# A change to a kernel

A Trainium2 kernel in Tile. Each change is traced through the code before it is run; then its result is given, and at the end why.

## The inputs

From the reference program:

~~~python
D_MODEL = 1024
BATCH = 1
SEQ = 512
DEPTH = 2
DEC_BATCH = 8
DEC_SEQ = 4
PAST_LEN = 4096
PAGE_SIZE = 128
N_MEM = 256
EPS = 1e-6
N_BRANCH = 3
BRANCH_W = D_MODEL // 2
POOL_WINDOWS = (2, 4, 8, 16)
POOL_GROUPS = len(POOL_WINDOWS)
POOL_GW = BRANCH_W // POOL_GROUPS
POOL_BUF = max(POOL_WINDOWS) - 1
DN_HEADS = 4
DN_HD = BRANCH_W // DN_HEADS
DN_CONV = 4
DN_CHUNK = 64
XA_HEADS = 4
XA_HD = BRANCH_W // XA_HEADS
PEER_HEADS = 8
PEER_NKEYS = 128
PEER_N = PEER_NKEYS * PEER_NKEYS
PEER_QD = 256
PEER_HALF = PEER_QD // 2
PEER_TOPK = 16
PEER_BLOCK = 128
OFF_POOL = 0
OFF_Q = OFF_POOL + BRANCH_W
OFF_Z = OFF_Q + 3 * BRANCH_W
OFF_BETA = OFF_Z + BRANCH_W
OFF_ALPHA = OFF_BETA + DN_HEADS
OFF_XQ = OFF_ALPHA + DN_HEADS
OFF_GATE = OFF_XQ + BRANCH_W
IN_COLS = OFF_GATE + N_BRANCH * D_MODEL
kernel_name = 'hybrid_pool_delta_peer_step'
~~~

The reference program's inputs, by name, type and shape:

~~~text
x_prompt: float32 [1, 512, 1024]
x_sample: float32 [8, 4, 1024]
state_pool: float32 [2, 8, 15, 512]
state_conv: float32 [2, 8, 3, 1536]
state_delta: float32 [2, 8, 4, 128, 128]
cache_mem_k: float32 [2, 8, 256, 4, 128]
cache_mem_v: float32 [2, 8, 256, 4, 128]
mem_prompt: float32 [1, 256, 1024]
g_mix: float32 [2, 1024]
w_in: float32 [2, 1024, 6152]
w_conv: float32 [2, 4, 1536]
a_log: float32 [2, 4]
dt_bias: float32 [2, 4]
g_dn_out: float32 [2, 128]
w_pool_grp: float32 [2, 4, 128, 128]
pool_scale: float32 [2, 512]
g_mem: float32 [2, 1024]
w_mem_kv: float32 [2, 1024, 1024]
w_branch: float32 [2, 3, 512, 1024]
w_o: float32 [2, 1024, 1024]
g_ffn: float32 [2, 1024]
w_peer_q: float32 [2, 1024, 2048]
peer_subkeys: float32 [2, 8, 2, 128, 128]
peer_u: float32 [2, 16384, 1024]
peer_v: float32 [2, 16384, 1024]
g_final: float32 [1024]
~~~

## The kernel

This version passes the check below. Parts that the changes do not touch are left out, as marked.

~~~python
import math
from contextlib import ExitStack
import numpy as np
import concourse.bass as bass
import concourse.tile as tile
from concourse import mybir
F32 = mybir.dt.float32
F32R = mybir.dt.float32r
F16 = mybir.dt.float16
U32 = mybir.dt.uint32
AF = mybir.ActivationFunctionType
OP = mybir.AluOpType
AX = mybir.AxisListType
P = 128
L = 2
D = 1024
NK = D // P
TP = 512
TS = 32
N = TP + TS
HN = N // 2
NB = 8
DT_ = 4
BW = 512
H = 4
HD = 128
NMEM = 256
EPS = 1e-6
WINS = (2, 4, 8, 16)
CHUNK = 64
PH = 8
NKEY = 128
TOPK = 16
LEVELS = (1, 2, 4, 8, 16, 32)
# ... lines 35 to 37 left out
NEG = -1e30
# ... lines 39 to 43 left out
OHT = 8
# ... lines 45 to 48 left out
KJ = KEEP * GA
GR = 4
APRE = 96
ROWPRE = 120
ROWSTEP = 2.5
RDONE = 6
PRE = 8
XAT = 20
LASTRUNS = ((2, 0), (1, 0), (2, 1), (0, 0), (1, 1), (0, 1))
LASTORDER = (2, 1, 0)
HERE0 = 2
HEREN = 2
# ... lines 61 to 67 stand in the diff
        self.tc, self.nc, self.a, self.es = tc, tc.nc, a, es
        self.dbg = dbg
        self.build()
    def show(self, name, ap):
        if self.dbg is not None and name in self.dbg:
            self.nc.sync.dma_start(self.a["dbg_" + name], ap)
    def pool(self, name, es=None, **kw):
        kw.setdefault("bufs", 1)
        if kw.get("space") is None:
            kw["reuse_waits"] = "tile"
        return (es or self.es).enter_context(self.tc.tile_pool(name=name, **kw))
    def split(self, hi, lo, src):
        self.nc.scalar.copy(hi, src)
        self.nc.vector.tensor_sub(lo, src, hi.bitcast(F32))
    def weights(self, src, n=1024, wr=None):
        nc = self.nc
        if wr is None:
# ... lines 85 to 90 left out
    def mm3(self, outs, wh, wl, xs, nk):
        nc = self.nc
        q = 0
        for k in range(nk):
            for w, part in ((wh, 0), (wh, 1), (wl, 0)):
                for o, x in zip(outs, xs):
                    nc.tensor.matmul(o, w[:, k * P:(k + 1) * P], x[part][:, k], start=(q == 0), stop=(q == 3 * nk - 1))
                q += 1
    @staticmethod
# ... lines 100 to 105 left out
    def rsqrt(self, pool, v, shape, np_=P):
# ... lines 107 to 110 left out
        if shape[1] == 1:
            nc.vector.scalar_tensor_tensor(t, v, y, y, op0=OP.mult, op1=OP.mult)
# ... lines 113 to 115 left out
        nc.vector.tensor_scalar(t, t, -0.5, 1.5, op0=OP.mult, op1=OP.add)
        nc.vector.tensor_mul(y, y, t)
        return y
    def rms(self, pool, xs, np_, junk):
# ... lines 120 to 123 left out
        for q, x in enumerate(xs):
# ... lines 125 to 128 left out
        nc.vector.tensor_scalar(v, ss[:, 0:1], 1.0 / D, EPS, op0=OP.mult, op1=OP.add)
        if n == 2:
            nc.vector.scalar_tensor_tensor(v, ss[:, 1:2], 1.0 / D, v, op0=OP.mult, op1=OP.add)
        return self.rsqrt(pool, v, [P, 1], np_)
    def rownorm(self, pool, xs, np_, g, h=None):
        if h is None:
# ... lines 135 to 143 left out
    def to_feat(self, h, np_, which, put):
        for s in range(2):
            pt = self.bank(which).rearrange("p (k t) -> p k t", k=4)[:, :, :np_]
# ... lines 147 to 157 left out
        ps = self.mm.tile([P, 2, 512], F32, name="mm")
# ... lines 159 to 161 left out
    def two(ap):
        return ap.rearrange("p (s t) -> p s t", s=2)
    def bank(self, which=0):
        if which == 2:
            self.turn ^= 1
            which = self.turn
        return self.banks[which].tile([P, 512], F32, name="sm")
    def build(self):
# ... lines 170 to 178 left out
        self.ident = kc[:, 0:P]
        self.sel = kc[:, P:]
        self.ones = cp.tile([P, 1], F32, name="ones")
        nc.vector.memset(self.ones, 1.0)
        self.vec = cp.tile([P, L, C_ALL], F32, name="vec")
        self.io = cp.tile([P, P, 2], F16, name="io")
        self.io16 = cp.tile([P, TOPK], F16, name="io16")
        self.rows = cp.tile([P, 2, 8], F16, name="rows")
# ... lines 187 to 189 left out
        self.kd = [self.dp.tile([P, H, NMEM], F32, name=f"kd{l}") for l in range(L)]
# ... lines 191 to 228 left out
    def mixer(self, l):
        nc, a = self.nc, self.a
        with ExitStack() as es:
            mx = self.pool("mx", es)
            self.cm = mx.tile([P, M_ALL, P], F32, name="cm")
            nc.sync.dma_start(self.cm, a["cmat"])
            new_br = lambda: (mx.tile([P, 4, N], F32R, name="brh"), mx.tile([P, 4, N], F32R, name="brl"))
            self.cols = mx.tile([P, 10, 17], F32, name="cols")
            self.rs = mx.tile([P, 34], F32, name="rs")
            self.qkv = mx.tile([P, 12, N], F32, name="qkv")
# ... lines 239 to 241 left out
            with ExitStack() as es2:
                at, cv, pp = (self.pool(n, es2) for n in ("at", "cv", "pp"))
# ... lines 244 to 246 left out
            with ExitStack() as es2:
                self.sgp = self.pool("sgp", es2, side="right")
                es3 = ExitStack()
                dl = self.pool("dl", es3)
# ... lines 251 to 277 left out
    def out_proj(self, l, pool, sink):
        nc = self.nc
        for grp in ((2, 3, 4), (0, 1)):
            ps = {}
            for i in grp:
                if i == 2:
                    ps[i] = [self.bank(1) for _ in range(2)]
# ... lines 285 to 287 left out
            for k in range(NK):
                wh, wl = self.weights(self.a["w_o"][l, k])
                for i in grp:
                    np_ = TILE[i]
                    c = slice(i * P, i * P + np_)
                    for q, (m, w) in enumerate(((self.mh, wh), (self.mh, wl), (self.ml, wh))):
# ... lines 294 to 304 left out
    def gate(self, l, n, dt):
        pg = self.inproj(l, CT_GATE + n * 8 + dt)
        sg = self.sgp.tile([P, N], F32, name="sg", bufs=2)
        self.nc.scalar.activation(self.two(sg), pg[:, :, :HN], AF.Sigmoid)
        return sg
    def branch(self, l, n, br, first, gates=None, done=None):
        nc = self.nc
        for dt in range(NK):
            if gates is None:
# ... lines 314 to 318 left out
            pb = self.mm.tile([P, 2, 512], F32, name="mm")
            self.mmh(pb, wh, wl, *br, 4)
            if first:
                nc.vector.tensor_mul(self.two(self.merged[:, dt]), pb[:, :, :HN], self.two(sg))
            else:
                nc.vector.tensor_mul(self.two(sg), pb[:, :, :HN], self.two(sg))
                nc.vector.tensor_add(self.merged[:, dt], self.merged[:, dt], sg)
            if done is not None:
                done(dt)
    def conv_part(self, l, cv):
        nc, a = self.nc, self.a
        vec = self.vec[:, l]
# ... lines 331 to 337 left out
        nc.sync.dma_start(wb, a["w_ba"][l])
        self.split(wbh, wbl, wb)
        ba = cv.tile([P, 2, 17], F32, name="ba")
        pw = self.mm.tile([P, 2, 512], F32, name="mm")[0:8]
        q = 0
        for k in range(NK):
            for x, w in ((self.hh, wbh), (self.hh, wbl), (self.hl, wbh)):
                for s in range(2):
                    nc.tensor.matmul(pw[:, s, :HN], w[:, k], x[:, k, s * HN:(s + 1) * HN],
                                     start=(q == 0), stop=(q == 3 * NK - 1))
                q += 1
# ... lines 349 to 360 stand in the diff
        for ct in list(range(CT_K, CT_V)) + list(range(0, CT_K)) + list(range(CT_V, CT_POOL)):
            ps = self.inproj(l, ct)
            cx = cv.tile([P, 3 + N], F32, name="cx", bufs=2)
            nc.gpsimd.memset(cx[:, 0:3], 0.0)
            nc.scalar.copy(self.two(cx[:, 3:3 + N]), ps[:, :, :HN])
            cs = cv.tile([P, NB, 7], F32, name="cs", bufs=2)
            nc.gpsimd.tensor_copy(cs[:, :, 0:3], st[:, ct])
            nc.gpsimd.tensor_copy(cs[:, :, 3:7], cx[:, 3 + TP:3 + N].rearrange("p (b t) -> p b t", b=NB))
            nc.gpsimd.tensor_copy(np_[:, ct], cx[:, TP:TP + 3])
            nc.gpsimd.tensor_copy(ns[:, ct], cs[:, :, 4:7])
            y = cv.tile([P, N], F32, name="cy", bufs=2)
            for dst, src in ((y[:, :TP], lambda j: cx[:, j:j + TP]),
                             (y[:, TP:].rearrange("p (b t) -> p b t", b=NB), lambda j: cs[:, :, j:j + DT_])):
                for j in range(4):
                    w = vec[:, C_CONV + ct * 4 + j:C_CONV + ct * 4 + j + 1]
                    if j == 0:
                        nc.vector.tensor_scalar(dst, src(0), w, None, op0=OP.mult)
                    else:
                        nc.vector.scalar_tensor_tensor(dst, src(j), w, dst, op0=OP.mult, op1=OP.add)
            nc.scalar.activation(self.qkv[:, ct], y, AF.Silu)
# ... lines 381 to 390 stand in the diff
        nc.vector.tensor_scalar(v, psq[:, :34], EPS, None, op0=OP.add)
        y = self.rsqrt(cv, v, [P, 34])
        nc.vector.tensor_copy(self.rs, y)
        nc.vector.tensor_scalar(self.rs[:, 0:16], y[:, 0:16], HD ** -0.5, None, op0=OP.mult)
        nc.vector.tensor_scalar(self.rs[:, 32:33], y[:, 32:33], HD ** -0.5, None, op0=OP.mult)
        nc.sync.dma_start(a["nconv_p"][l], np_)
        nc.sync.dma_start(a["nconv_s"][l], ns)
    def gates_small(self, l, cv, ba, vec):
        nc = self.nc
        c = self.cols
        t = [cv.tile([P, 17], F32, name=f"gs{i}") for i in range(5)]
        x, e, s, s2, p = t
        nc.scalar.activation(c[:, 0], ba[:, 0], AF.Sigmoid)
        nc.vector.tensor_add(x, ba[:, 1], vec[:, C_DTB:C_DTB + 17])
        nc.vector.scalar_tensor_tensor(e, x, -1.0, x, op0=OP.mult, op1=OP.max)
        nc.scalar.activation(e, e, AF.Exp, scale=-1.0)
        nc.vector.tensor_scalar(s, e, 2.0, None, op0=OP.add)
# ... lines 408 to 410 left out
        nc.vector.tensor_scalar(p, s2, 1.0 / 15, None, op0=OP.mult)
        for d in (13, 11, 9, 7, 5, 3):
            nc.vector.scalar_tensor_tensor(p, p, 1.0 / d, s2, op0=OP.add, op1=OP.mult)
        nc.vector.scalar_tensor_tensor(p, p, 1.0, s, op0=OP.add, op1=OP.mult)
        nc.vector.tensor_scalar(x, x, 0.0, None, op0=OP.max)
        nc.vector.scalar_tensor_tensor(x, p, 2.0, x, op0=OP.mult, op1=OP.add)
        nc.scalar.activation(e, vec[:, C_ALOG:C_ALOG + 17], AF.Exp)
        nc.vector.scalar_tensor_tensor(c[:, 1], x, -1.0, e, op0=OP.mult, op1=OP.mult)
        pc = self.bank()
        cm = self.cm
        for o, (m64, m4) in ((0, (M_T64, M_T4)), (17, (M_B64, M_B4))):
            nc.tensor.matmul(pc[:, o:o + 16], cm[:, m64], c[:, 1, 0:16], start=True, stop=True)
            nc.tensor.matmul(pc[:, o + 16:o + 17], cm[:, m4], c[:, 1, 16:17], start=True, stop=True)
        nc.vector.tensor_copy(c[:, 2:4].rearrange("p a b -> p (a b)"), pc[:, :34])
        nc.scalar.activation(c[:, 4], c[:, 2], AF.Exp)
        nc.vector.tensor_sub(c[:, 5], c[:, 3], c[:, 2])
        nc.scalar.activation(c[:, 5], c[:, 5], AF.Exp)
        nc.vector.tensor_mul(c[:, 6], c[:, 0], c[:, 4])
    def mem_feats(self, mp, l, mem):
# ... lines 430 to 434 left out
        for i in range(2):
            h = mp.tile([P, D], F32, name="m_h", bufs=2)
            if l == 0:
                r = mp.tile([P, 1], F32, name=f"m_r{i}")
                self.nc.vector.tensor_copy(r, self.rms(mp, [mem[i]], P, h))
                self.mem_r.append(r)
            self.scaled(h, [mem[i]], self.mem_r[i], g, P)
            c = slice(i * P, (i + 1) * P)
            self.to_feat(h, P, 0, lambda k, pt: self.split(mh[:, k:k + 4, c], ml[:, k:k + 4, c], pt))
        return mh, ml
    def mem_kv(self, mp, l, feats):
# ... lines 446 to 448 left out
        for ct in range(4):
            wh, wl = self.weights(a["w_mk"][l, ct])
            ps = self.bank()
            self.mm3([ps[:, :NMEM]], wh, wl, [(mh, ml)], NK)
            nc.scalar.copy(kT[:, ct], ps[:, :NMEM])
        nc.sync.dma_start(a["memk"][l], kT)
        nc.sync.dma_start(self.kd[l], kT)
        vm = mp.tile([P, 2, BW], F32, name="vm_", bufs=2)
        ps = [self.bank() for _ in range(2)]
        for k2 in range(NK // 2):
            wh, wl = self.weights(a["w_mv"][l, k2])
            for kk in range(2):
                k = k2 * 2 + kk
                for q, (x, w) in enumerate(((mh, wh), (mh, wl), (ml, wh))):
                    for i in range(2):
                        nc.tensor.matmul(ps[i], x[:, k, i * P:(i + 1) * P], w[:, kk * BW:(kk + 1) * BW],
                                         start=(k == 0 and q == 0), stop=(k == NK - 1 and q == 2))
        for i in range(2):
# ... lines 467 to 581 stand in the diff
        ss = dl.tile([P, 4], F32, name="f_ss", bufs=2)[:, :nh]
        sq = dl.tile([P, P], F32, name="f_sq", bufs=2)
        for h in range(nh):
            nc.scalar.activation(sq, po[:, h], AF.Square, accum_out=ss[:, h:h + 1])
        v = dl.tile([P, 4], F32, name="f_v", bufs=2)[:, :nh]
        nc.vector.tensor_scalar(v, ss, 1.0 / HD, EPS, op0=OP.mult, op1=OP.add)
        r = self.rsqrt(dl, v, [P, nh])
        on = po
        for h in range(nh):
            nc.vector.tensor_scalar(on[:, h], po[:, h], r[:, h:h + 1], None, op0=OP.mult)
        pt = self.bank(1)
# ... lines 593 to 646 stand in the diff
        def state(h):
            S0 = dl.tile([P, NB, P], F32, name="S0", bufs=2)
            nc.sync.dma_start(S0, a["state_delta"][l, :, h * NB:(h + 1) * NB])
            return S0
# ... lines 651 to 660 stand in the diff
                S0 = state(g // NB)
            nc.tensor.matmul(ps[:, g], S0[:, g % NB], wq[:, g], start=True, stop=True)
# ... lines 663 to 669 stand in the diff
        vn = dl.tile([P, P], F32, name="s_vn")
# ... lines 671 to 682 stand in the diff
            if c % 2 == 0:
                S0 = state(h)
            p = self.bank(1).rearrange("p (b e) -> p b e", b=4)
            for j in range(4):
                b = (c % 2) * 4 + j
                nc.tensor.matmul(p[:, j], kdm[h * 32:(h + 1) * 32, b], vn[h * 32:(h + 1) * 32], start=True, stop=True)
# ... lines 689 to 695 stand in the diff
    def pool_part(self, l, pp, ypool):
        nc, a = self.nc, self.a
        vec = self.vec[:, l]
        st = pp.tile([P, 4, NB, 15], F32, name="p_st")
        nc.sync.dma_start(st, a["state_pool"][l])
        wg = pp.tile([P, 4, P], F32, name="p_wg")
        nc.sync.dma_start(wg, a["w_pool"][l])
        np_ = pp.tile([P, 4, 15], F32, name="p_np")
        ns = pp.tile([P, 4, NB, 15], F32, name="p_ns")
        ramp = pp.tile([P, 16], F32, name="p_ramp")
        nc.vector.tensor_scalar(ramp, self.io[:, 0:16, 0], 1.0, None, op0=OP.add)
        nc.vector.reciprocal(ramp, ramp)
        E = 15
        for ct in range(4):
            win = WINS[ct]
            ps = self.inproj(l, CT_POOL + ct)
            ex = pp.tile([P, E + N], F32, name="p_ex", bufs=2)
            nc.gpsimd.memset(ex[:, 0:E], 0.0)
            nc.scalar.copy(self.two(ex[:, E:E + N]), ps[:, :, :HN])
            es_ = pp.tile([P, NB, E + DT_], F32, name="p_es", bufs=2)
            nc.gpsimd.tensor_copy(es_[:, :, 0:E], st[:, ct])
            nc.gpsimd.tensor_copy(es_[:, :, E:], ex[:, E + TP:].rearrange("p (b t) -> p b t", b=NB))
            nc.gpsimd.tensor_copy(np_[:, ct], ex[:, TP:TP + E])
            nc.gpsimd.tensor_copy(ns[:, ct], es_[:, :, DT_:])
            cur, cur_s, step, lo = ex, es_, 1, 0
            while step < win:
                nx = pp.tile([P, E + TP], F32, name="p_sum", bufs=2)
                nxs = pp.tile([P, NB, E + DT_], F32, name="p_sums", bufs=2)
                lo += step
                nc.vector.tensor_add(nx[:, lo:E + TP], cur[:, lo:E + TP], cur[:, lo - step:E + TP - step])
                nc.vector.tensor_add(nxs[:, :, lo:], cur_s[:, :, lo:], cur_s[:, :, lo - step:E + DT_ - step])
# ... lines 727 to 729 left out
            nc.vector.scalar_tensor_tensor(d[:, r:TP], cur[:, E + r:E + TP], 1.0 / win, ex[:, E + r:E + TP],
                                           op0=OP.mult, op1=OP.subtract)
            nc.vector.tensor_mul(d[:, :r], cur[:, E:E + r], ramp[:, :r])
            nc.vector.tensor_sub(d[:, :r], d[:, :r], ex[:, E:E + r])
            nc.vector.scalar_tensor_tensor(d[:, TP:].rearrange("p (b t) -> p b t", b=NB), cur_s[:, :, E:],
                                           1.0 / win, es_[:, :, E:], op0=OP.mult, op1=OP.subtract)
            yp = pp.tile([P, N], F32, name="p_y")
            for s in range(2):
                pm = self.bank()[:, :HN]
                c = slice(s * HN, (s + 1) * HN)
                nc.tensor.matmul(pm, wg[:, ct], d[:, c], start=True, stop=True)
                nc.scalar.activation(yp[:, c], pm, AF.Copy, scale=vec[:, C_PSC + ct:C_PSC + ct + 1])
            nc.sync.dma_start(ypool[:, ct], yp)
        nc.sync.dma_start(a["npool_p"][l], np_)
        nc.sync.dma_start(a["npool_s"][l], ns)
    def softmax_rows(self, at, ps, nh):
        nc = self.nc
        sc = HD ** -0.5
        mx = at.tile([P, 2], F32, name="a_mx", bufs=2)[:, :nh]
        nc.vector.tensor_reduce(mx, ps, axis=AX.X, op=OP.max)
        nc.vector.tensor_scalar(mx, mx, -sc, None, op0=OP.mult)
        p = at.tile([P, 2, NMEM], F32, name="a_p", bufs=2)[:, :nh]
        sums = at.tile([P, 2], F32, name="a_sum", bufs=2)[:, :nh]
        for j in range(nh):
            nc.scalar.activation(p[:, j], ps[:, j], AF.Exp, bias=mx[:, j:j + 1], scale=sc,
                                 accum_out=sums[:, j:j + 1])
        nc.vector.reciprocal(sums, sums)
        for j in range(nh):
            nc.vector.tensor_scalar(p[:, j], p[:, j], sums[:, j:j + 1], None, op0=OP.mult)
        return p
    def attention(self, l, at, br):
        nc, a = self.nc, self.a
        brh, brl = br
        self.kT = at.tile([P, H, NMEM], F32, name="kT")
        self.vm = at.tile([P, 2, BW], F32, name="vm")
        nc.sync.dma_start(self.kT, self.kd[l])
# ... lines 766 to 770 left out
        for i in range(4):
            pts = []
            for hp in range(2):
# ... lines 774 to 778 left out
                pt = self.bank(1).rearrange("p (h m) -> p h m", h=4)
# ... lines 780 to 785 left out
            po = self.bank(1).rearrange("p (h t) -> p h t", h=4)
# ... lines 787 to 792 left out
        ps = self.bank(1)
# ... lines 794 to 803 left out
        pt = self.bank(1)
# ... lines 805 to 808 left out
        po = self.bank(1)
        pm = at.tile([P, H, 2, NB, TS], F32, name="a_pm")
# ... lines 811 to 823 left out
        pt = self.bank(1)
# ... lines 825 to 866 left out
    def peer(self, l):
# ... lines 868 to 874 left out
        with ExitStack() as es:
# ... lines 876 to 931 left out
            fn = self.pool("fn", es)
# ... lines 933 to 936 left out
            with ExitStack() as es2:
                dv, dn = self.pool("dv", es2), self.pool("dn", es2)
                po = [self.mm.tile([P, 2, 512], F32, name="mm") for _ in range(2)]
                po = [[p[:, 0], p[:, 1]] for p in po] + [[self.bank(1) for _ in range(2)]]
# ... lines 941 to 943 left out
                at = {-(-(o + 1) * (ng - 1) // len(rest)): q for o, q in enumerate(rest)}
# ... lines 945 to 1045 left out
    def gather(self, l, gp, acc, last):
        nc, a = self.nc, self.a
        h2t = []
        for t in range(2):
            h2t.append(gp.tile([P, D], F32, name=f"h2t{t}"))
# ... lines 1051 to 1064 left out
        rows = []
# ... lines 1066 to 1148 left out
    def second_stage(self, sp, val, idx, out):
# ... lines 1150 to 1152 left out
        def tl(name, shape, dt, bufs=1):
            return sp.tile([P, NX] + shape, dt, name=name, bufs=bufs)[:, :nb]
# ... lines 1155 to 1187 left out
        both = tl("oh", [TOPK, TOPK], F16)
# ... lines 1189 to 1200 left out
        sh = [P, nb, TOPK, TOPK]
# ... lines 1202 to 1214 left out
    def make_g(self, l, sp, gd, i, F):
# ... lines 1216 to 1219 left out
        gl = sp.tile([P, P], F16, name="glT")
# ... lines 1221 to 1227 left out
        for c in range(0, P, OHT):
            if c % ST == 0:
                stage = sp.tile([P, P, ST], F32, name="stage", bufs=2)
            sh = [P, OHT // 2, P, 2]
            def row(t):
                return t[:, c:c + OHT].rearrange("p (b t) -> p b t", t=2)[:, :, None, :].to_broadcast(sh)
            keys = self.io[:, None, :, :].to_broadcast(sh)
            p_, q_, qh, ql = (sp.tile(sh, F16, name=n, bufs=2) for n in ("ohp", "ohq", "ohh", "ohl"))
            nc.vector.tensor_tensor(p_, keys, row(i1), op=OP.is_equal)
            nc.vector.tensor_tensor(q_, keys, row(i2), op=OP.is_equal)
            nc.vector.tensor_tensor(qh, q_, row(gh), op=OP.mult)
            nc.vector.tensor_tensor(ql, q_, row(gl), op=OP.mult)
            self.spend(dve=2.9)
            for b in range(0, OHT, 4):
                ps = self.bank(2).rearrange("p (t j) -> p t j", t=4)
                for t in range(4):
                    w, half = (b + t) // 2, t % 2
                    nc.tensor.matmul(ps[:, t], p_[:, w, :, half], qh[:, w, :, half], start=True, stop=False)
                    nc.tensor.matmul(ps[:, t], p_[:, w, :, half], ql[:, w, :, half], start=False, stop=True)
# ... lines 1247 to 1255 left out
def _layout(inp):
    f = {k: np.asarray(v) for k, v in inp.items()}
    o = {}
    def cols(w):
        w = np.asarray(w)
        lead = w.shape[:-2]
        r, c = w.shape[-2:]
        w = w.reshape(*lead, r // P, P, c // P, P)
        n = len(lead)
        w = w.transpose(*range(n), n + 2, n + 1, n, n + 3)
        return np.ascontiguousarray(w).reshape(*lead, c // P, P, (r // P) * P)
    x = np.concatenate([f["x_prompt"].reshape(TP, D), f["x_sample"].reshape(TS, D)], 0)
    o["x"] = np.zeros((5, P, D), np.float32)
    o["x"].reshape(5 * P, D)[:N] = x
# ... lines 1270 to 1274 left out
    for off, n in ((512, 1536), (0, 512), (2048, 512), (2568, 512), (3080, 3072)):
        order.append(w[:, :, off:off + n])
    o["w_in"] = cols(np.concatenate(order, -1))
    o["w_ba"] = np.ascontiguousarray(w[:, :, 2560:2568].reshape(L, NK, P, 8).transpose(0, 2, 1, 3))
    o["w_mk"] = cols(f["w_mem_kv"][:, :, :BW])
    o["w_mv"] = np.ascontiguousarray(
        f["w_mem_kv"][:, :, BW:].reshape(L, NK // 2, 2, P, BW).transpose(0, 1, 3, 2, 4)).reshape(L, NK // 2, P, 2 * BW)
    o["w_branch"] = cols(f["w_branch"])
    o["w_o"] = np.ascontiguousarray(f["w_o"].reshape(L, NK, P, D))
    o["w_pq"] = cols(f["w_peer_q"])
    o["w_pool"] = np.ascontiguousarray(f["w_pool_grp"].transpose(0, 2, 1, 3))
    o["subk"] = np.ascontiguousarray(f["peer_subkeys"].transpose(0, 4, 1, 2, 3).reshape(L, P, 16, NKEY))
    u = f["peer_u"].reshape(L, P, P, NK, P)
    o["u"] = np.ascontiguousarray(u.transpose(0, 2, 4, 3, 1)).reshape(L, P, P, NK * P)
    o["v"] = f["peer_v"]
    o["u_rows"] = f["peer_u"]
    o["state_pool"] = np.ascontiguousarray(f["state_pool"].reshape(L, NB, 15, 4, P).transpose(0, 4, 3, 1, 2))
    o["state_conv"] = np.ascontiguousarray(f["state_conv"].reshape(L, NB, 3, 12, P).transpose(0, 4, 3, 1, 2))
    o["state_delta"] = np.ascontiguousarray(f["state_delta"].transpose(0, 3, 2, 1, 4)).reshape(L, P, 32, P)
    o["cache_k"] = np.ascontiguousarray(f["cache_mem_k"].transpose(0, 4, 3, 1, 2))
    cv = f["cache_mem_v"].reshape(L, NB, 2, P, H, HD)
    o["cache_v"] = np.ascontiguousarray(cv.transpose(0, 3, 4, 1, 2, 5)).reshape(L, P, H, NB, NMEM)
    o["mem"] = f["mem_prompt"].reshape(2, P, D)
    def feat(v):
        return v.reshape(-1, P).T
    vec = []
    for l in range(L):
        parts = [feat(f["pool_scale"][l]), feat(f["g_dn_out"][l]),
# ... lines 1303 to 1321 stand in the diff
    own = (np.arange(2 * P)[None, :] // TS == np.arange(2 * P)[None, :] % TS // DT_) & (i[:, None] >= 0)
    m[M_OWN], m[M_OWN + 1] = own[:, :P], own[:, P:]
    o["cmat"] = np.ascontiguousarray(m.transpose(1, 0, 2))
    o["iota_t"] = np.ascontiguousarray(np.broadcast_to(i[None, :, None], (P, P, 2)).astype(np.float16))
    o["iota16"] = np.ascontiguousarray(np.broadcast_to(np.arange(TOPK)[None, :], (P, TOPK)).astype(np.float16))
    n = np.array([TOPK // (r + 1) for r in range(8)])
    o["rows"] = np.ascontiguousarray(np.broadcast_to(np.stack([np.cumsum(n), n])[None], (P, 2, 8)).astype(np.float16))
    return o
_OUTS = {
    "y": (5, P, D), "npool_p": (L, P, 4, 15), "nconv_p": (L, P, 12, 3), "ndelta_p": (L, P, H, P),
    "memk": (L, P, H, NMEM), "memv": (L, P, 2, BW), "npool_s": (L, P, 4, NB, 15),
    "nconv_s": (L, P, 12, NB, 3), "ndelta_s": (L, P, 32, P),
}
def _unlayout(r):
    y = np.asarray(r["y"]).reshape(5 * P, D)[:N]
    c = np.ascontiguousarray
    return (
        c(y[:TP].reshape(1, TP, D)), c(y[TP:].reshape(NB, DT_, D)),
        c(r["npool_p"].transpose(0, 3, 2, 1).reshape(L, 1, 15, BW)),
        c(r["nconv_p"].transpose(0, 3, 2, 1).reshape(L, 1, 3, 3 * BW)),
        c(r["ndelta_p"].transpose(0, 2, 1, 3).reshape(L, 1, H, HD, HD)),
        c(r["memk"].transpose(0, 3, 2, 1).reshape(L, 1, NMEM, H, HD)),
        c(r["memv"].transpose(0, 2, 1, 3).reshape(L, 1, NMEM, H, HD)),
        c(r["npool_s"].transpose(0, 3, 4, 2, 1).reshape(L, NB, 15, BW)),
        c(r["nconv_s"].transpose(0, 3, 4, 2, 1).reshape(L, NB, 3, 3 * BW)),
        c(r["ndelta_s"].reshape(L, P, H, NB, P).transpose(0, 3, 2, 1, 4)),
    )
def kernel(**inputs):
# ... lines 1350 to 1359 left out
    return _unlayout({k: np.asarray(r.results[0][k]) for k in _OUTS})
~~~

## The check

Each version is built for the chip and then run in the instruction-level simulator with its race detector on. The run must end, and the outputs must be finite and agree with the reference within bounds. A version can fail by a data race, a semaphore race, a deadlock, NaN or inf, wrong values, a read of memory that it has not written, or a refusal by the build. The simulator fills memory that was never written with NaN and refuses most reads of bytes that still belong to an earlier tile. Tile gives a tile its slot at its first write; tiles of one tag take their slots in the order in which the code first writes them, while other ready work may be reordered; a deadlock over slots is found when the kernel is built.

## Change 1, to the kernel above

~~~diff
--- before.py
+++ after.py
@@ -61,7 +61,9 @@
 CT_Q, CT_K, CT_V, CT_POOL, CT_Z, CT_XQ, CT_GATE = 0, 4, 8, 12, 16, 20, 24
 C_PSC, C_GDN, C_CONV, C_ALOG, C_DTB = 0, 4, 5, 53, 70
 C_ALL = 87
-M_T64, M_B64, M_N64, M_T4, M_B4, M_N4, M_LV, M_BM, M_OWN, M_ALL = 0, 1, 2, 3, 4, 5, 6, 12, 13, 15
+M_T64, M_B64, M_T4, M_B4, M_N4, M_LV, M_BM, M_OWN, M_PAIR, M_ALL = 0, 1, 2, 3, 4, 5, 7, 8, 10, 14
+Q_N, Q_I, Q_LV = 0, 1, 2
+HALVES = ((0, CHUNK), (CHUNK, P))
 K_ALL = P + TS
 class Body:
     def __init__(self, tc, a, es, dbg=None):
@@ -349,12 +351,14 @@
         bt = cv.tile([P, N], F32, name="bt")[0:8]
         nc.scalar.copy(self.two(bt), pw[:, :, :HN])
         pb = self.bank()
-        for i in range(4):
-            nc.tensor.transpose(pb[:, i * 8:(i + 1) * 8], bt[:, i * P:(i + 1) * P], self.ident[0:8, 0:8])
+        for i in range(TP // CHUNK):
+            for r, (lo, hi) in enumerate(HALVES):
+                nc.tensor.matmul(pb[lo:hi, i * 4:(i + 1) * 4], bt[:, i * CHUNK:(i + 1) * CHUNK], self.ident[0:8, r:8:2],
+                                 start=True, stop=True)
         for h in range(H):
             nc.tensor.matmul(pb[h * 32:(h + 1) * 32, 32:34], bt[:, TP:N], self.ident[0:8, h:8:4], start=True, stop=True)
-        nc.vector.tensor_copy(ba[:, :, 0:16].rearrange("p s (i h) -> p i s h", h=H),
-                              pb[:, 0:32].rearrange("p (i s h) -> p i s h", s=2, h=H))
+        nc.vector.tensor_copy(ba[:, :, 0:16].rearrange("p s (i h) -> p i s h", h=2),
+                              pb[:, 0:32].rearrange("p (i s h) -> p i s h", s=2, h=2))
         nc.vector.tensor_copy(ba[:, :, 16], pb[:, 32:34])
         self.gates_small(l, cv, ba, vec)
         psq = self.bank()
@@ -381,10 +385,12 @@
             if ct < CT_V:
                 sq = cv.tile([P, N], F32, name="csq", bufs=2)
                 nc.scalar.activation(sq, self.qkv[:, ct], AF.Square)
-                for i in range(4):
-                    nc.tensor.matmul(psq[:, ct * 4 + i:ct * 4 + i + 1], sq[:, i * P:(i + 1) * P], self.ones,
+                h, s = ct % 4, ct // 4
+                lo, hi = HALVES[h % 2]
+                for i in range(TP // CHUNK):
+                    o = s * 16 + i * 2 + h // 2
+                    nc.tensor.matmul(psq[lo:hi, o:o + 1], sq[:, i * CHUNK:(i + 1) * CHUNK], self.ones,
                                      start=True, stop=True)
-                h, s = ct % 4, ct // 4
                 nc.tensor.matmul(psq[h * 32:(h + 1) * 32, 32 + s:33 + s], sq[:, TP:N], self.ones,
                                  start=True, stop=True)
         v = cv.tile([P, 34], F32, name="c_v")
@@ -467,115 +473,166 @@
             nc.scalar.copy(vm[:, i], ps[i])
         nc.sync.dma_start(a["memv"][l], vm)
         nc.sync.dma_start(self.vd[l], vm)
-    def delta_prep(self, g, dl, kraw, qraw, vraw, nh):
+    @staticmethod
+    def by_head(t):
+        return t.rearrange("p (c q) (r t) -> p c (q r) t", c=2, r=2)
+    @staticmethod
+    def by_chunk(x):
+        return x.rearrange("p h (c t) -> p c h t", c=2)
+    def pairs_of(self, fn):
+        for b in range(4):
+            for lo, hi in HALVES:
+                fn(b, lo, hi)
+    def delta_prep(self, g, dl, kraw, qraw, vraw):
         nc, cm = self.nc, self.cm
         c0 = g * 4
-        w = nh * P
-        sh = [P, nh, P]
-        smp = nh == 1
-        lev = LEVELS[:2] if smp else LEVELS
+        pm = cm[:, M_PAIR:].rearrange("p a b -> p (a b)").rearrange("p (a b) -> p a b", b=CHUNK)
+        def full():
+            return self.bank().rearrange("p (b t) -> p b t", b=4)
+        def half():
+            return self.bank()[:, :4 * CHUNK].rearrange("p (b t) -> p b t", b=4)
+        def col(j):
+            return self.cols[:, j, c0:c0 + 4, None].to_broadcast([P, 4, P])
+        def tl(name, bufs=1):
+            return dl.tile([P, 4, P], F32, name=name, bufs=bufs)
+        def th(name, bufs=1):
+            return dl.tile([P, 4, CHUNK], F32, name=name, bufs=bufs)
+        def mask(i):
+            return pm[:, i:i + 1].to_broadcast([P, 4, CHUNK])
+        def rows(x):
+            p = full()
+            for b in range(4):
+                nc.tensor.transpose(p[:, b], x[:, b:b + 1].to_broadcast([P, P]), self.ident)
+            return p
+        def product(w, x):
+            p = half()
+            self.pairs_of(lambda b, lo, hi: nc.tensor.matmul(p[lo:hi, b], w[lo:hi, b], x(b, lo, hi),
+                                                             start=True, stop=True))
+            return p
+        k, q, kb, qg = tl("d_k"), tl("d_q"), tl("d_x"), tl("d_qg", 2)
+        nc.vector.tensor_mul(self.by_head(k), self.by_chunk(kraw), self.by_head(rows(self.rs[:, 16 + c0:20 + c0])))
+        nc.vector.tensor_mul(kb, k, rows(self.cols[:, 0, c0:c0 + 4]))
+        nc.vector.tensor_mul(self.by_head(q), self.by_chunk(qraw), self.by_head(rows(self.rs[:, c0:c0 + 4])))
+        pg = full()
+        for b in range(4):
+            nc.tensor.matmul(pg[:, b], self.cols[:, 1, c0 + b:c0 + b + 1].to_broadcast([P, P]), cm[:, M_T64],
+                             start=True, stop=True)
+        egr = tl("d_egr")
+        nc.scalar.activation(egr, pg, AF.Exp)
+        gl = dl.tile([P, 2, H], F32, name="d_gl", bufs=2)
+        nc.gpsimd.tensor_copy(gl, self.by_head(egr)[:, :, :, CHUNK - 1])
+        nc.vector.tensor_mul(qg, q, egr)
+        ph = half()
+        self.pairs_of(lambda b, lo, hi: nc.tensor.matmul(
+            ph[lo:hi, b], self.cols[lo:hi, 1, c0 + b:c0 + b + 1].to_broadcast([CHUNK, CHUNK]), cm[lo:hi, M_T64, lo:hi],
+            start=True, stop=True))
+        et = th("d_et")
+        for b in range(4):
+            nc.vector.scalar_tensor_tensor(et[:, b], ph[:, b], self.cols[:, 2, c0 + b:c0 + b + 1], pm[:, Q_N],
+                                           op0=OP.subtract, op1=OP.add)
+        nc.scalar.activation(et, et, AF.Exp)
+        at, attn = th("d_at"), th("d_attn", 2)
+        for dst, x in ((at, kb), (attn, q)):
+            pa = half()
+            self.pairs_of(lambda b, lo, hi: nc.tensor.matmul(pa[lo:hi, b], k[:, b, lo:hi], x[:, b, lo:hi],
+                                                             start=True, stop=True))
+            nc.vector.tensor_mul(dst, pa, et)
+        pk = full()
+        for b in range(4):
+            nc.tensor.transpose(pk[:, b], k[:, b], self.ident)
+        kbg, kd, vb = tl("d_kbg"), tl("d_kd", 2), tl("d_egr")
+        nc.vector.tensor_mul(kbg, pk, col(6))
+        nc.vector.tensor_mul(kd, pk, col(5))
+        vo = tl("d_vo")
+        nc.gpsimd.tensor_copy(self.by_head(vo), self.by_chunk(vraw))
+        pk = full()
+        for b in range(4):
+            nc.tensor.transpose(pk[:, b], vo[:, b], self.ident)
+        nc.vector.tensor_mul(vb, pk, col(0))
+        dtm = th("d_dt", 2)
+        for i in range(len(LEVELS)):
+            ats = th("d_ats")
+            nc.gpsimd.tensor_tensor(ats, at, mask(Q_LV + i), op=OP.mult)
+            if i == 0:
+                nc.vector.tensor_tensor(dtm, mask(Q_I), ats, op=OP.subtract)
+                p = product(dtm, lambda b, lo, hi: self.ident[lo:hi, lo:hi])
+                dm = th("d_d", 2)
+                nc.scalar.copy(dm, p)
+                continue
+            p = product(ats, lambda b, lo, hi: dm[lo:hi, b])
+            xm = th("d_xm")
+            nc.scalar.copy(xm, p)
+            p2 = product(dtm, lambda b, lo, hi: xm[lo:hi, b]) if i + 1 < len(LEVELS) else None
+            p = product(xm, lambda b, lo, hi: dtm[lo:hi, b])
+            if p2 is not None:
+                dn = th("d_d", 2)
+                nc.vector.tensor_sub(dn, dm, p2)
+                dm = dn
+            dn = th("d_dt", 2)
+            nc.vector.tensor_sub(dn, dtm, p)
+            dtm = dn
+        pu = full()
+        self.pairs_of(lambda b, lo, hi: nc.tensor.matmul(pu[lo:hi, b], dtm[lo:hi, b], vb[lo:hi, b], start=True, stop=True))
+        u = tl("d_u", 2)
+        nc.scalar.copy(u, pu)
+        pw = full()
+        self.pairs_of(lambda b, lo, hi: nc.tensor.matmul(pw[:, b, lo:hi], kbg[lo:hi, b], dtm[lo:hi, b],
+                                                         start=True, stop=True))
+        wt = tl("d_wt", 2)
+        nc.scalar.copy(wt, pw)
+        return dict(u=u, wt=wt, attn=attn, qg=qg, kd=kd, gl=gl)
+    def sample_prep(self, dl, kraw, qraw, vraw):
+        nc, cm = self.nc, self.cm
+        sh = [P, P]
         def psum():
-            return self.bank()[:, :w].rearrange("p (h t) -> p h t", h=nh)
+            return self.bank()[:, :P]
         def col(j):
-            return self.cols[:, j, c0:c0 + nh, None].to_broadcast(sh)
+            return self.cols[:, j, 16:17].to_broadcast(sh)
         def tl(name, bufs=1):
-            return dl.tile([P, nh, P], F32, name=name, bufs=bufs)
-        two = 1 if smp else 2
-        def rows(cs):
+            return dl.tile(sh, F32, name=name, bufs=bufs)
+        def rows(c):
             p = psum()
-            for h in range(nh):
-                nc.tensor.transpose(p[:, h], cs[h].to_broadcast([P, P]), self.ident)
+            nc.tensor.transpose(p, c.to_broadcast(sh), self.ident)
             return p
-        if smp:
-            rk = [self.rs[:, 33:34]]
-            rq = [self.rs[:, 32:33]]
-        else:
-            rk = [self.rs[:, 16 + h * 4 + g:17 + h * 4 + g] for h in range(H)]
-            rq = [self.rs[:, h * 4 + g:1 + h * 4 + g] for h in range(H)]
-        k, q, kb, qg = tl("d_k"), tl("d_q"), tl("d_x"), tl("d_qg", two)
-        nc.vector.tensor_mul(k, kraw, rows(rk))
-        nc.vector.tensor_mul(kb, k, rows([self.cols[:, 0, c0 + h:c0 + h + 1] for h in range(nh)]))
-        nc.vector.tensor_mul(q, qraw, rows(rq))
-        pg = psum()
-        for h in range(nh):
-            nc.tensor.matmul(pg[:, h], self.cols[:, 1, c0 + h:c0 + h + 1].to_broadcast([P, P]),
-                             cm[:, M_T4 if smp else M_T64], start=True, stop=True)
+        def product(w, x):
+            p = psum()
+            nc.tensor.matmul(p, w, x, start=True, stop=True)
+            return p
+        def flip(x):
+            p = psum()
+            nc.tensor.transpose(p, x, self.ident)
+            return p
+        k, q, kb, qg = tl("d_k"), tl("d_q"), tl("d_x"), tl("d_qg")
+        nc.vector.tensor_mul(k, kraw, rows(self.rs[:, 33:34]))
+        nc.vector.tensor_mul(kb, k, rows(self.cols[:, 0, 16:17]))
+        nc.vector.tensor_mul(q, qraw, rows(self.rs[:, 32:33]))
+        pg = product(self.cols[:, 1, 16:17].to_broadcast(sh), cm[:, M_T4])
         egr, et = tl("d_egr"), tl("d_et")
         nc.scalar.activation(egr, pg, AF.Exp)
-        gl = None
-        if not smp:
-            gl = dl.tile([P, 2, nh], F32, name="d_gl", bufs=2)
-            for hf in range(2):
-                nc.gpsimd.tensor_copy(gl[:, hf], egr[:, :, (hf + 1) * CHUNK - 1])
-        for h in range(nh):
-            nc.vector.scalar_tensor_tensor(et[:, h], pg[:, h], self.cols[:, 2, c0 + h:c0 + h + 1],
-                                           cm[:, M_N4 if smp else M_N64], op0=OP.subtract, op1=OP.add)
+        nc.vector.scalar_tensor_tensor(et, pg, self.cols[:, 2, 16:17], cm[:, M_N4], op0=OP.subtract, op1=OP.add)
         nc.scalar.activation(et, et, AF.Exp)
         nc.vector.tensor_mul(qg, q, egr)
-        pa = psum()
-        for h in range(nh):
-            nc.tensor.matmul(pa[:, h], k[:, h], kb[:, h], start=True, stop=True)
-        at = tl("d_at")
-        nc.vector.tensor_mul(at, pa, et)
-        pa = psum()
-        for h in range(nh):
-            nc.tensor.matmul(pa[:, h], k[:, h], q[:, h], start=True, stop=True)
-        attn = tl("d_attn", two)
-        nc.vector.tensor_mul(attn, pa, et)
-        pk = psum()
-        for h in range(nh):
-            nc.tensor.transpose(pk[:, h], k[:, h], self.ident)
-        kbg, kd, vb = tl("d_et"), tl("d_kd", two), tl("d_vb" if smp else "d_egr")
+        at, attn = tl("d_at"), tl("d_attn")
+        nc.vector.tensor_mul(at, product(k, kb), et)
+        nc.vector.tensor_mul(attn, product(k, q), et)
+        pk = flip(k)
+        kbg, kd, vb = tl("d_et"), tl("d_kd"), tl("d_vb")
         nc.vector.tensor_mul(kbg, pk, col(6))
         nc.vector.tensor_mul(kd, pk, col(5))
-        pk = psum()
-        for h in range(nh):
-            nc.tensor.transpose(pk[:, h], vraw[:, h], self.ident)
-        nc.vector.tensor_mul(vb, pk, col(0))
-        dtm = tl("d_dt", 2)
-        for i, s in enumerate(lev):
-            ats = tl("d_ats")
-            nc.gpsimd.tensor_tensor(ats, at, cm[:, M_LV + i][:, None, :].to_broadcast(sh), op=OP.mult)
-            if i == 0:
-                nc.vector.tensor_tensor(dtm, self.ident[:, None, :].to_broadcast(sh), ats, op=OP.subtract)
-                p = psum()
-                for h in range(nh):
-                    nc.tensor.transpose(p[:, h], dtm[:, h], self.ident)
-                dm = tl("d_d", 2)
-                nc.scalar.copy(dm, p)
-                continue
-            p = psum()
-            for h in range(nh):
-                nc.tensor.matmul(p[:, h], ats[:, h], dm[:, h], start=True, stop=True)
-            xm = tl("d_x")
-            nc.scalar.copy(xm, p)
-            if i + 1 < len(lev):
-                p = psum()
-                for h in range(nh):
-                    nc.tensor.matmul(p[:, h], dtm[:, h], xm[:, h], start=True, stop=True)
-                dn = tl("d_d", 2)
-                nc.vector.tensor_sub(dn, dm, p)
-                dm = dn
-            p = psum()
-            for h in range(nh):
-                nc.tensor.matmul(p[:, h], xm[:, h], dtm[:, h], start=True, stop=True)
-            dn = tl("d_dt", 2)
-            nc.vector.tensor_sub(dn, dtm, p)
-            dtm = dn
-        pu = psum()
-        for h in range(nh):
-            if smp:
-                nc.tensor.matmul(pu[:, h], vb[:, h], dtm[:, h], start=True, stop=True)
-            else:
-                nc.tensor.matmul(pu[:, h], dtm[:, h], vb[:, h], start=True, stop=True)
-        u = tl("d_u", two)
-        nc.scalar.copy(u, pu)
-        pw = psum()
-        for h in range(nh):
-            nc.tensor.matmul(pw[:, h], kbg[:, h], dtm[:, h], start=True, stop=True)
-        wt = tl("d_wt", two)
-        nc.scalar.copy(wt, pw)
-        return dict(u=u, wt=wt, attn=attn, qg=qg, kd=kd, egr=egr, gl=gl)
+        nc.vector.tensor_mul(vb, flip(vraw), col(0))
+        dtm, ats, dm, xm = tl("d_dt", 2), tl("d_ats", 2), tl("d_d"), tl("d_x")
+        nc.gpsimd.tensor_tensor(ats, at, cm[:, M_LV], op=OP.mult)
+        nc.vector.tensor_sub(dtm, self.ident, ats)
+        nc.scalar.copy(dm, flip(dtm))
+        ats = tl("d_ats", 2)
+        nc.gpsimd.tensor_tensor(ats, at, cm[:, M_LV + 1], op=OP.mult)
+        nc.scalar.copy(xm, product(ats, dm))
+        dn = tl("d_dt", 2)
+        nc.vector.tensor_sub(dn, dtm, product(xm, dtm))
+        u, wt = tl("d_u"), tl("d_wt")
+        nc.scalar.copy(u, product(vb, dn))
+        nc.scalar.copy(wt, product(kbg, dn))
+        return dict(u=u, wt=wt, attn=attn, qg=qg, kd=kd, egr=egr)
     def delta_finish(self, l, dl, po, t0, nh):
         nc = self.nc
         w = nh * P
@@ -593,54 +650,59 @@
         for h in range(nh):
             nc.tensor.transpose(pt[:, h * P:(h + 1) * P], on[:, h], self.ident)
         n = w // 4
-        nc.vector.scalar_tensor_tensor(self.qkv[:, 0:H, t0:t0 + n], pt[:, :w].rearrange("p (h t) -> p h t", h=4),
-                                       self.vec[:, l, C_GDN:C_GDN + 1], self.z[:, :, t0:t0 + n],
-                                       op0=OP.mult, op1=OP.mult)
+        dst, z = self.qkv[:, 0:H, t0:t0 + n], self.z[:, :, t0:t0 + n]
+        if nh == 1:
+            parts = [(dst, pt[:, :w].rearrange("p (h t) -> p h t", h=4), z)]
+        else:
+            x = self.by_head(pt.rearrange("p (b t) -> p b t", b=4))
+            dst, z = self.by_chunk(dst), self.by_chunk(z)
+            parts = [(dst[:, c], x[:, c], z[:, c]) for c in range(2)]
+        for d, x, y in parts:
+            nc.vector.scalar_tensor_tensor(d, x, self.vec[:, l, C_GDN:C_GDN + 1], y, op0=OP.mult, op1=OP.mult)
     def delta(self, l, dl):
         nc, a = self.nc, self.a
         S = None
-        def psum():
-            return self.bank(1).rearrange("p (h e) -> p h e", h=H)
         def prep(g):
             t0 = g * P
             return self.delta_prep(g, dl, self.qkv[:, CT_K:CT_V, t0:t0 + P], self.qkv[:, 0:CT_K, t0:t0 + P],
-                                   self.qkv[:, CT_V:CT_POOL, t0:t0 + P], H)
+                                   self.qkv[:, CT_V:CT_POOL, t0:t0 + P])
+        heads = [(h // 2, h, *HALVES[h % 2]) for h in range(H)]
         todo = [prep(0)]
         for g in range(4):
-            t0 = g * P
             if g < 3:
                 todo.append(prep(g + 1))
             r = todo.pop(0)
-            vn = dl.tile([P, H, P], F32, name="d_vn")
-            on = dl.tile([P, H, P], F32, name="f_o")
-            for hf in range(2):
-                lo, hi = hf * CHUNK, (hf + 1) * CHUNK
-                if S is None:
-                    nc.vector.tensor_copy(vn[lo:hi], r["u"][lo:hi])
-                else:
-                    p = psum()
-                    for h in range(H):
-                        nc.tensor.matmul(p[lo:hi, h], r["wt"][:, h, lo:hi], S[:, h], start=True, stop=True)
-                    nc.vector.tensor_sub(vn[lo:hi], r["u"][lo:hi], p[lo:hi])
-                p = psum()
-                for h in range(H):
-                    nc.tensor.matmul(p[:, h], r["kd"][lo:hi, h], vn[lo:hi, h], start=True, stop=True)
+            on = dl.tile([P, 4, P], F32, name="f_o")
+            for c in range(2):
+                blk = slice(c * 2, c * 2 + 2)
+                u, wt, kd, qg, attn = (r[n][:, blk] for n in ("u", "wt", "kd", "qg", "attn"))
+                vn = u
+                if S is not None:
+                    p = self.bank(1)[:, :2 * P].rearrange("p (b e) -> p b e", b=2)
+                    for b, h, lo, hi in heads:
+                        nc.tensor.matmul(p[lo:hi, b], wt[:, b, lo:hi], S[:, h], start=True, stop=True)
+                    vn = dl.tile([P, 2, P], F32, name="d_vn", bufs=2)
+                    nc.vector.tensor_sub(vn, u, p)
+                p = self.bank(1).rearrange("p (h e) -> p h e", h=H)
+                for b, h, lo, hi in heads:
+                    nc.tensor.matmul(p[:, h], kd[lo:hi, b], vn[lo:hi, b], start=True, stop=True)
                 S2 = dl.tile([P, H, P], F32, name="d_S", bufs=2)
                 if S is None:
                     nc.vector.tensor_copy(S2, p)
                 else:
                     for h in range(H):
-                        nc.vector.scalar_tensor_tensor(S2[:, h], S[:, h], r["gl"][:, hf, h:h + 1], p[:, h],
+                        nc.vector.scalar_tensor_tensor(S2[:, h], S[:, h], r["gl"][:, c, h:h + 1], p[:, h],
                                                        op0=OP.mult, op1=OP.add)
-                p = psum()
-                for h in range(H):
+                p = self.bank(1)[:, :2 * P].rearrange("p (b e) -> p b e", b=2)
+                for pair in (heads[:2], heads[2:]):
                     if S is not None:
-                        nc.tensor.matmul(p[lo:hi, h], r["qg"][:, h, lo:hi], S[:, h], start=True, stop=False)
-                    nc.tensor.matmul(p[lo:hi, h], r["attn"][lo:hi, h, lo:hi], vn[lo:hi, h],
-                                     start=S is None, stop=True)
-                nc.scalar.copy(on[lo:hi], p[lo:hi])
+                        for b, h, lo, hi in pair:
+                            nc.tensor.matmul(p[lo:hi, b], qg[:, b, lo:hi], S[:, h], start=True, stop=False)
+                    for b, h, lo, hi in pair:
+                        nc.tensor.matmul(p[lo:hi, b], attn[lo:hi, b], vn[lo:hi, b], start=S is None, stop=True)
+                nc.scalar.copy(on[:, blk], p)
                 S = S2
-            self.delta_finish(l, dl, on, t0, H)
+            self.delta_finish(l, dl, on, g * P, 4)
         nc.sync.dma_start(a["ndelta_p"][l], S)
     def delta_sample(self, l, dl):
         nc, a = self.nc, self.a
@@ -651,10 +713,10 @@
         raw = dl.tile([P, 3, P], F32, name="s_raw")
         for s in range(3):
             nc.gpsimd.tensor_copy(raw[:, s].rearrange("p (h t) -> p h t", h=4), self.qkv[:, s * 4:s * 4 + 4, TP:N])
-        r = self.delta_prep(4, dl, raw[:, 1:2], raw[:, 0:1], raw[:, 2:3], 1)
+        r = self.sample_prep(dl, raw[:, 1], raw[:, 0], raw[:, 2])
         wq = dl.tile([P, 32, 8], F32, name="s_wq")
-        nc.vector.tensor_copy(wq[:, :, 0:4], r["wt"][:, 0].rearrange("p (g t) -> p g t", t=4))
-        nc.vector.tensor_copy(wq[:, :, 4:8], r["qg"][:, 0].rearrange("p (g t) -> p g t", t=4))
+        nc.vector.tensor_copy(wq[:, :, 0:4], r["wt"].rearrange("p (g t) -> p g t", t=4))
+        nc.vector.tensor_copy(wq[:, :, 4:8], r["qg"].rearrange("p (g t) -> p g t", t=4))
         ps = self.bank(1)[:, :256].rearrange("p (g t) -> p g t", t=8)
         for g in range(32):
             if g % NB == 0:
@@ -663,7 +725,7 @@
         vnT = dl.tile([P, P], F32, name="s_vnT")
         o1 = dl.tile([P, P], F32, name="s_o1")
         nc.vector.tensor_sub(vnT.rearrange("p (g t) -> p g t", t=4),
-                             r["u"][:, 0].rearrange("p (g t) -> p g t", t=4), ps[:, :, 0:4])
+                             r["u"].rearrange("p (g t) -> p g t", t=4), ps[:, :, 0:4])
         nc.vector.tensor_copy(o1.rearrange("p (g t) -> p g t", t=4), ps[:, :, 4:8])
         pt = self.bank(1)
         nc.tensor.transpose(pt[:, :P], vnT, self.ident)
@@ -671,12 +733,12 @@
         nc.vector.tensor_copy(vn, pt[:, :P])
         po = self.bank(1)
         nc.tensor.matmul(po[:, :P], o1, self.ident, start=True, stop=False)
-        nc.tensor.matmul(po[:, :P], r["attn"][:, 0], vn, start=False, stop=True)
+        nc.tensor.matmul(po[:, :P], r["attn"], vn, start=False, stop=True)
         on = dl.tile([P, 1, P], F32, name="f_o")
         nc.scalar.copy(on[:, 0], po[:, :P])
         self.delta_finish(l, dl, on, TP, 1)
         kdm = dl.tile([P, NB, P], F32, name="s_kdm")
-        nc.vector.tensor_tensor(kdm, r["kd"].to_broadcast([P, NB, P]),
+        nc.vector.tensor_tensor(kdm, r["kd"][:, None].to_broadcast([P, NB, P]),
                                 self.cm[:, M_BM, 0:NB][:, :, None].to_broadcast([P, NB, P]), op=OP.mult)
         for c in range(8):
             h = c // 2
@@ -689,7 +751,7 @@
             for j in range(4):
                 b = (c % 2) * 4 + j
                 g = c * 4 + j
-                nc.vector.scalar_tensor_tensor(S0[:, b], S0[:, b], r["egr"][:, 0, g * 4 + 3:g * 4 + 4], p[:, j],
+                nc.vector.scalar_tensor_tensor(S0[:, b], S0[:, b], r["egr"][:, g * 4 + 3:g * 4 + 4], p[:, j],
                                                op0=OP.mult, op1=OP.add)
             if c % 2 == 1:
                 nc.sync.dma_start(a["ndelta_s"][l, :, h * NB:(h + 1) * NB], S0)
@@ -1303,19 +1365,24 @@
                  f["w_conv"][l].reshape(4, 12, P).transpose(2, 1, 0).reshape(P, 48)]
         for name in ("a_log", "dt_bias"):
             v = f[name][l]
-            parts += [np.broadcast_to(np.tile(v, 4), (P, 16)), np.repeat(v, 32)[:, None]]
+            parts += [np.repeat(np.tile(v.reshape(1, 2, 2), (8, 1, 1)).reshape(16, 2).T, CHUNK, 0), np.repeat(v, 32)[:, None]]
         vec.append(np.concatenate(parts, 1))
     o["vec"] = np.ascontiguousarray(np.stack(vec, 1))
     i = np.arange(P)
     m = np.zeros((M_ALL, P, P), np.float32)
-    for c, (mt, mb, mn) in ((CHUNK, (M_T64, M_B64, M_N64)), (DT_, (M_T4, M_B4, M_N4))):
+    for c, (mt, mb) in ((CHUNK, (M_T64, M_B64)), (DT_, (M_T4, M_B4))):
         same = i[:, None] // c == i[None, :] // c
         m[mt] = same & (i[:, None] <= i[None, :])
         m[mb] = same
-        m[mn] = np.where(m[mt] > 0, 0.0, NEG)
-    for q, s in enumerate(LEVELS):
+    m[M_N4] = np.where(m[M_T4] > 0, 0.0, NEG)
+    levels = []
+    for s in LEVELS:
         blk = i[:, None] // (2 * s) == i[None, :] // (2 * s)
-        m[M_LV + q] = blk & ((i[:, None] // s) % 2 == 0) & ((i[None, :] // s) % 2 == 1)
+        levels.append(blk & ((i[:, None] // s) % 2 == 0) & ((i[None, :] // s) % 2 == 1))
+    m[M_LV], m[M_LV + 1] = levels[:2]
+    pair = [np.where(m[M_T64] > 0, 0.0, NEG), np.eye(P)] + levels
+    pair = np.stack([np.concatenate([x[:CHUNK, :CHUNK], x[CHUNK:, CHUNK:]]) for x in pair], 1)
+    m[M_PAIR:] = pair.reshape(P, 4, P).transpose(1, 0, 2)
     sel = i[:, None] % TS == np.arange(TS)[None, :]
     o["cid"] = np.ascontiguousarray(np.concatenate([np.eye(P), sel], 1).astype(np.float32))
     m[M_BM, :, :NB] = (i[:, None] // DT_) % NB == np.arange(NB)[None, :]
~~~

### Trace

1. The hunks, in order.
- Constants: `M_N64` goes; `M_LV` keeps 2 planes, `M_BM`=7, `M_OWN`=8, `M_PAIR`=10, `M_ALL`=14; new `Q_*`, `HALVES`.
- `conv_part`, `pb`: 4 transposes become 16 matmuls into `pb[lo:hi, i*4:(i+1)*4]`; the copy into `ba` uses h=2.
- `conv_part`, `psq`: sums go to `psq[lo:hi, o]`, 64 tokens each.
- `delta_prep`: new layout, block b = (chunk c, head pair q), partition half r = head parity; matmuls via `pairs_of` into `self.bank()`; tags `d_k`, `d_q`, `d_x`, `d_qg`, `d_egr`, `d_gl`, `d_et`, `d_at`, `d_attn`, `d_kbg`, `d_kd`, `d_vo`, `d_dt`, `d_ats`, `d_d`, `d_xm`, `d_u`, `d_wt`. New `sample_prep`.
- `delta_finish`: the last multiply is split per chunk.
- `delta`: per-chunk loop over `heads`, `self.bank(1)`, tags `d_vn`, `d_S`, `f_o`.
- `delta_sample` (four hunks): the `[:, 0]` index is dropped.
- `_layout`: `a_log`/`dt_bias` columns, masks, `m[M_PAIR:]`.

2. `pb` and `ba`. `ident[0:8, r:8:2]` selects rows r, r+2, r+4, r+6 of `bt`: beta r, beta r+2, alpha r, alpha r+2, that is (s, q) with head 2q+r. i=0 writes columns 0:4, i=7 columns 28:32; both halves are written each trip. The copy reads `(i s h)` = 8×2×2 = 32 and lands at `ba[:, s, i*2+q]`. All operands start at partition 0, so these are column tiles of one row tile. Every matmul is `start=True, stop=True`, so cleared bits harm nothing. Columns 0:34 are full before the read.

3. `psq`. ct=4 (h=0, s=1): partitions 0:64, o=16,18,…,30. ct=5: 64:128, the same columns. ct=6: o=17,…,31 on 0:64. ct=3 (h=3, s=0): 64:128, o=1,…,15. Columns 0:32 are covered on both halves, 32:34 as before. `rs[:, 0:16]` remains q, `16:32` k; column index i*2+q matches step 2.

4. Host constants. `v.reshape(1,2,2)` is (q, r); tiled to (8,2,2), reshaped (16,2), transposed (2,16), repeated by 64: (128,16), row half r, column i*2+q. Width 16+1 = 17 agrees with `C_ALOG`=53, `C_DTB`=70. `pair` has 2+6 = 8 masks, stacked (128,8,64), reshaped (128,4,128) into planes 10:14; `pm` undoes this to 8×64. `Q_LV+i` reaches 7 at i=5. `M_T64` and `M_B64` are block diagonal at 64, so `gates_small` sums inside each head half.

5. Layout in `delta_prep`. For g=0 `c0`=0, g=3 `c0`=12: columns 12:16 = chunks 6, 7, b = c*2+q. `rows` yields `p[:, b, r*64+t]`; `by_head` views it as [c][2q+r][t], and `by_chunk(kraw)` as [c][h][t]. They agree, each with three free dims. `(q r)` merges, q step 128 and r step 64. `gl` takes t=63 per (c, h), shape [P,2,4], read later as `gl[:, c, h]`. The GpSimd instructions read `egr`, `vraw`, `at` and the masks, all SBUF.

6. Slots. `vb = tl("d_egr")` has one slot: `egr` is last read by the `gl` copy and `tensor_mul(qg, q, egr)`, both before `vb` is written. `d_xm` is read by two products before the next level writes it. `p2` and `p` are live together: is a bank free? `mem_kv` holds `[self.bank() for _ in range(2)]` open through one accumulation, so that pool has at least two slots. With `vn = u` at g=0, c=0, `d_u` (bufs 2) holds groups 0 and 1; group 2's write follows group 0's readers, which need nothing from it. No cycle forms. The SBUF total cannot be formed from the printed lines; several tiles halve, `d_kbg` and `d_vo` add 2 KiB each.

7. Row tiles in `product` and `ph`. `matmul(p[lo:hi, b], w[lo:hi, b], …)` alternates tile (0,0) and tile (64,64) in one bank. The Trainium skill, "PSUM — Partial Sum Buffer", quotes the vendor that different row tiles may not access one bank at once and software must order them; the collision it measured is for one bank and one quadrant. Here the first writes quadrants 0-1 and the second quadrants 2-3. By the measured rule these are clear; by the vendor's whole-bank wording they are suspect, and the first such place is `ph`. `pu` has the same form. `pa` uses full-K operands `k[:, b, lo:hi]`, column tiles only, which the same page allows.

8. Row tiles in `pw`. The line is `matmul(pw[:, b, lo:hi], kbg[lo:hi, b], dtm[lo:hi, b])`. `kbg[lo:hi, b]` is 64×128, so the output spans all 128 partitions.
- b=0, rows 0:64: bank columns 0:64, quadrants 0-3.
- b=0, rows 64:128: columns 64:128, quadrants 0-3.
- b=3, last pair: columns 384:448 and 448:512.
`pw = full()` is a single [P,512] tile, one bank. Consecutive instructions come from row tiles 0 and 64 of one tiling mode and write the same bank and the same quadrants, 64 fp32 columns each. What orders them? The Trainium skill, "TensorE: Matmul & The Clock Gate", states that matmuls start and end in program order but that those in distinct row groups run concurrently, a few ns apart. The byte ranges are disjoint, so no data dependency exists; Tile gives two TensorE instructions queue order only, and no wait is printed in `pairs_of`. The PSUM page reports the collision error for this pairing at four or more columns. The removed code used full-K `kbg[:, h]`, so the hazard is new. It is a PSUM bank conflict, present in `prep(0)` of layer 0.

9. State update in `delta`. `heads` = (0,0,0,64), (0,1,64,128), (1,2,0,64), (1,3,64,128). `matmul(p[:, h], kd[lo:hi, b], vn[lo:hi, b])` alternates row tiles 0, 64, 0, 64 into columns 0:128 … 384:512 of one `bank(1)` tile on all partitions. The removed loop kept one `lo:hi` per bank tile. This is the conflict of step 8 a second time, on each of the 8 chunks.

10. Output accumulation. For b=0: `qg` with `start=True` on 0:64 and on 64:128, then `attn` with `start=False` on each. A start clears bits only in its own quadrants, so h=1's start leaves h=0's bits. Pair b=1 starts after b=0 has finished adding, and matmuls complete in order; data in columns 0:128 stays. With `S is None` each matmul starts alone. The sums are right.

11. Remaining hunks. `sample_prep` runs the two levels with [P,P] tiles; `xm` takes `d_x` after `kb`'s one read, `kbg` takes `d_et` after both multiplies by `et`. `kd[:, None]` broadcasts to [P,8,P]. `delta_finish` writes `dst[:, c]` from `x[:, c]`, both [P,4,64], head order 2q+r; these q columns of `qkv` were read by `prep(g)` earlier.

12. Weighing. Indices, masks, slots and accumulation flags trace correctly, so no refusal, unwritten read or wrong sum is shown by the printed lines. The unordered row-tile writes are fixed in the instruction stream on every schedule. `pw` in `prep(0)` is the first certain one, `ph` comes earlier if the whole bank counts, and the state update follows. The forecast is a PSUM bank conflict reported as a data race.

Verdict before the run: it fails with a data race (chance of passing: 22 in 100).

### Result

The version failed with a data race.

~~~text
PsumBankConflict: PSUM bank conflict (core 0): PE WRITE(sm_3605) and the earlier PE WRITE(sm_3605) both use PSUM bank 1, partitions 0-31, and nothing orders them: the earlier instruction is PE instruction #2214 and engine PE is only synchronized with PE instructions through #2199. PSUM collision: two Tensor Engine matmuls from different row tiles (stationary operands at SBUF partitions 0 and 64, tiling mode 64x128) write the same PSUM bank quadrant (partitions 0-127 and 0-127) without ordering. The PE array runs different row tiles of one tiling mode concurrently; on trn2 this is NRT error 1004 (PSUM_COLLISION) at 4 or more fp32 columns per matmul and silently wrong sums at 1-2 columns.
Prior Instruction I-3606 :  PE Matmult out=[dt.float32@sm_3605_set:[[512, 128], [1, 64]]] in=[dt.float32@d_dt_3592_set:[[256, 64], [1, 64]], dt.float32@d_kbg_3402_set:[[512, 64], [1, 128]]] start_tensor_calc=True stop_tensor_calc=True tile_size=(64, 128) tile_position=(0, 0) 
Current Instruction I-3607 :  PE Matmult out=[dt.float32@sm_3605_set+64:[[512, 128], [1, 64]]] in=[dt.float32@d_dt_3592_set+16384:[[256, 64], [1, 64]], dt.float32@d_kbg_3402_set+32768:[[512, 64], [1, 128]]] start_tensor_calc=True stop_tensor_calc=True tile_size=(64, 128) tile_position=(64, 0) 
~~~

## Trying a fix

Step 8 found it: `sm_3605` is `pw`, I-3606 reads `kbg` rows 0:64 at tile (0, 0), I-3607 rows 64:128 at (64, 0), both over partitions 0-127. Step 9's state update repeats it. Each row tile needs its own bank tile.

~~~diff
--- before.py
+++ after.py
@@ -576,9 +576,10 @@
         u = tl("d_u", 2)
         nc.scalar.copy(u, pu)
-        pw = full()
-        self.pairs_of(lambda b, lo, hi: nc.tensor.matmul(pw[:, b, lo:hi], kbg[lo:hi, b], dtm[lo:hi, b],
+        pw = [half() for _ in HALVES]
+        self.pairs_of(lambda b, lo, hi: nc.tensor.matmul(pw[lo // CHUNK][:, b], kbg[lo:hi, b], dtm[lo:hi, b],
                                                          start=True, stop=True))
         wt = tl("d_wt", 2)
-        nc.scalar.copy(wt, pw)
+        for pr, (lo, hi) in zip(pw, HALVES):
+            nc.scalar.copy(wt[:, :, lo:hi], pr)
         return dict(u=u, wt=wt, attn=attn, qg=qg, kd=kd, gl=gl)
     def sample_prep(self, dl, kraw, qraw, vraw):
@@ -684,13 +685,14 @@
                     vn = dl.tile([P, 2, P], F32, name="d_vn", bufs=2)
                     nc.vector.tensor_sub(vn, u, p)
-                p = self.bank(1).rearrange("p (h e) -> p h e", h=H)
+                pd = [self.bank(1)[:, :2 * P].rearrange("p (b e) -> p b e", b=2) for _ in HALVES]
                 for b, h, lo, hi in heads:
-                    nc.tensor.matmul(p[:, h], kd[lo:hi, b], vn[lo:hi, b], start=True, stop=True)
+                    nc.tensor.matmul(pd[h % 2][:, b], kd[lo:hi, b], vn[lo:hi, b], start=True, stop=True)
                 S2 = dl.tile([P, H, P], F32, name="d_S", bufs=2)
                 if S is None:
-                    nc.vector.tensor_copy(S2, p)
+                    for r2 in range(2):
+                        nc.vector.tensor_copy(S2[:, r2:H:2], pd[r2])
                 else:
                     for h in range(H):
-                        nc.vector.scalar_tensor_tensor(S2[:, h], S[:, h], r["gl"][:, c, h:h + 1], p[:, h],
+                        nc.vector.scalar_tensor_tensor(S2[:, h], S[:, h], r["gl"][:, c, h:h + 1], pd[h % 2][:, h // 2],
                                                        op0=OP.mult, op1=OP.add)
                 p = self.bank(1)[:, :2 * P].rearrange("p (b e) -> p b e", b=2)
~~~

Row tiles 0 and 64 now write separate live bank tiles, and reuse of a bank waits for its reader. `ph`, `product` and `pu` came before the failing matmul and were not reported; their quadrants are disjoint. Two tiles open at once need two slots per pool, which `mem_kv` and `out_proj` already use. Remaining risks are the unprinted SBUF total, mixed tiling modes in the output sum, and a value fault not reached before. Chance of passing: 85 in 100.

The patched version passed the check.

The run confirms that both hunks together build and give right values, though the patched version was not run on a chip. The patch cures the fault: the row tiles still run without a wait between them, in separate banks. It needs two copies out of `pw` where one stood, and two out of `pd` when `S is None`, and two bank tiles are open at once in `pw` and in the state update. The `pd` hunk was not tested alone, so its need is not proven by a run.

## Why change 1 failed

The deciding rule comes from the Trainium skill, "PSUM — Partial Sum Buffer": TensorE writes from different row tiles of one tiling mode into one bank and quadrant collide, with error 1004 at four or more fp32 columns. At the 64 columns of `pw` a chip would be harmed too. The vendor wording quoted there is wider and covers the whole bank. Before the change, full-K `kbg[:, h]` gave a single row tile.

The trace in hindsight. Step 8 decided it and holds, with the right pair, columns and cause. Step 7's doubt is settled for the checker: `ph`, `product` and `pu` write different quadrants per row tile, came before the failing matmul without a report and stand unchanged in the patched version; for the chip the vendor's whole-bank wording stays open. Step 9's conflict was not reached by the failing run, and the patched version removes it. Step 6 inferred two slots for `self.bank()` from `mem_kv`, the pool lines being left out, and could not form the SBUF total; the build accepted both. The patched version keeps the indices and masks of steps 2 to 5, and its outputs agree with the reference.

To carry over. When a change splits a matmul's contraction into partition halves, check the output partitions of each half: matmuls from different row tiles of one tiling mode that write the same quadrants of one PSUM tile can collide even on disjoint columns when nothing orders them. Such row tiles can be given a PSUM tile each, or a wait or an explicit drain between them.
